# A change to a kernel

A Trainium2 kernel in raw Bass. Each change is traced through the code before it is run; then its result is given, and at the end why.

## The inputs

From the reference program:

~~~python
D_MODEL = 1024
BATCH = 1
SEQ = 1024
DEPTH = 1
DEC_BATCH = 8
DEC_SEQ = 1
PAST_LEN = 2048
PAGE_SIZE = 128
MLA_HEADS = 8
MLA_Q_RANK = 256
MLA_KV_RANK = 128
MLA_NOPE_DIM = 64
MLA_ROPE_DIM = 32
MLA_V_DIM = 64
MLA_LATENT = MLA_KV_RANK + MLA_ROPE_DIM
DIL_PATTERNS = ((128, 1), (512, 4), (2048, 16))
DIL_GROUP_HEADS = 4
DIL_HEADS = DIL_GROUP_HEADS * len(DIL_PATTERNS)
DIL_HEAD_DIM = 64
D_FF = 2816
ROPE_THETA = 10000.0
RMS_EPS = 1e-6
Q_BLOCK = 128
N_BRANCHES = 2
IN_SPLITS = (MLA_Q_RANK, MLA_KV_RANK, MLA_ROPE_DIM,
             DIL_HEADS * DIL_HEAD_DIM, DIL_HEADS * DIL_HEAD_DIM, DIL_HEADS * DIL_HEAD_DIM,
             N_BRANCHES * D_MODEL)
IN_COLS = sum(IN_SPLITS)
kernel_name = "mla_dilated_gated_macaron_step"
~~~

The reference program's inputs, by name, type and shape:

~~~text
x_prompt: float32 [1, 1024, 1024]
x_sample: float32 [8, 1, 1024]
cache_mla: float32 [1, 160, 128, 160]
cache_win0: float32 [1, 8, 128, 2, 4, 64]
cache_win1: float32 [1, 8, 512, 2, 4, 64]
cache_win2: float32 [1, 8, 2048, 2, 4, 64]
page_table: int32 [8, 16]
norm_ffn1: float32 [1, 1024]
ffn1_w_gate: float32 [1, 1024, 2816]
ffn1_w_up: float32 [1, 1024, 2816]
ffn1_w_down: float32 [1, 2816, 1024]
norm_mix: float32 [1, 1024]
w_in: float32 [1, 1024, 4768]
b_gate: float32 [1, 2048]
mla_q_norm: float32 [1, 256]
mla_kv_norm: float32 [1, 128]
mla_w_uq: float32 [1, 256, 768]
mla_w_uk: float32 [1, 128, 8, 64]
mla_w_uv: float32 [1, 128, 8, 64]
w_o_mla: float32 [1, 512, 1024]
w_o_dil: float32 [1, 256, 1024]
w_out: float32 [1, 1024, 1024]
norm_ffn2: float32 [1, 1024]
ffn2_w_gate: float32 [1, 1024, 2816]
ffn2_w_up: float32 [1, 1024, 2816]
ffn2_w_down: float32 [1, 2816, 1024]
norm_final: float32 [1024]
~~~

## The kernel

This version passes the check below. Parts that the changes do not touch are left out, as marked.

~~~python
from contextlib import ExitStack
import numpy as np
import concourse.bass as bass
from concourse import mybir
F32 = mybir.dt.float32
F32R = mybir.dt.float32r
BF16 = mybir.dt.bfloat16
U16 = mybir.dt.uint16
I32 = mybir.dt.int32
ALU = mybir.AluOpType
ACT = mybir.ActivationFunctionType
AX = mybir.AxisListType.X
P = 128
# ... lines 14 to 16 left out
NS = 8
TOK = SEQ + NS
# ... lines 19 to 27 left out
NG = 3
GH = 4
HD = 64
# ... lines 31 to 33 left out
NPG = PAST // P
LAT = 160
MSCALE = float(96 ** -0.5)
DSCALE = float(HD ** -0.5)
# ... lines 38 to 42 left out
U_MIX = U_GATE + 16
# ... lines 44 to 47 left out
RAW = 2
UW = 1024
PW = 768
G_NORM = [0, 8, 16, 24]
G_Q, G_KV, G_BIAS = 32, 34, 35
N_GAIN = 51
# ... lines 54 to 60 stand in the diff
class Tally:
    def __init__(self, sem):
        self.sem, self.k = sem, 0
    def by(self, instruction):
        instruction.then_inc(self.sem, 1)
        self.k += 1
        return self.k
def build(nc, io):
    with ExitStack() as ctx:
# ... lines 70 to 73 left out
        rope_m = sb("rope_m", [P, TOK])
# ... lines 75 to 97 left out
        def at(offset, name, shape, dt=F32):
            n = 4
            for s in shape[1:]:
                n *= s
            assert offset % 32 == 0 and offset + n <= ARENA, (name, offset, n)
            return nc.alloc_sbuf_tensor_at(name, shape, dt, offset=base + offset)
# ... lines 104 to 128 left out
        rope_c = at(115616, "rope_c", [P, TOK])
        rope_s = at(119744, "rope_s", [P, TOK])
# ... lines 131 to 162 left out
        kv_d = at(115616, "kv_d", [P, NG, NS, 512])
        q_b = at(164768, "q_b", [P, NS, NG * 256])
        qk_d = at(189344, "qk_d", [P, 2, NG, 256])
        u_d = at(73984, "u_d", [NS * GH, 3, NG * HD])
        n_d = at(76288, "n_d", [NS * GH, 16])
        qk_n = at(76352, "qk_n", [NS * GH, NG * HD])
        s_d = at(77120, "s_d", [P, NG, NS * GH])
# ... lines 170 to 175 stand in the diff
        gprobs = at(49152, "gprobs", [P, 2, 1024])
        gprobsT = at(57344, "gprobsT", [P, 2, 1024])
        rec = at(65536, "rec", [P, NREC, 264])
        recs = at(123872, "recs", [P, NG, 8, 264])
        wgt = at(25344, "wgt", [P, NG, 8, 4])
        dsum = at(25728, "dsum", [P, 2, 8, 4])
# ... lines 182 to 190 left out
        ps = ctx.enter_context(nc.psum_tensor("ps", [P, 8, 512], F32))
# ... lines 192 to 276 left out
        qd_landed = sem("qd_landed")
        dd_pe = sem("dd_pe")
        dd_v = sem("dd_v")
        dd_act = sem("dd_act")
# ... lines 281 to 290 left out
        go_kept = sem("go_kept")
# ... lines 292 to 319 left out
        def add_square(eng, V, q, t, m):
# ... lines 321 to 331 left out
            V.tensor_tensor(acc[:, tile(t)], other, sq[:, e % 4, 0:w], ALU.add).then_inc(acc_done, 1)
# ... lines 333 to 337 left out
        def group_tile(g, n):
            s, per = STRIDE[g], SEQ // P // STRIDE[g]
            first = n // per + (n % per) * P * s
            return slice(first, first + (P - 1) * s + 1, s)
# ... lines 342 to 358 left out
        assert len(PT_GROUPS) == 24
# ... lines 360 to 369 left out
        def filler(S):
            i, s = divmod(S, 16)
            j = None
            first = 4 if i == 0 else 0
            if i < 3 and first <= s < first + 10:
                j = 10 * (i + 1) + s - first
# ... lines 376 to 385 left out
        DM_QABS, DM_SN, DM_NEG, DM_S_NEW, DM_RDEN, DM_NEW_T, DM_SCALED, DM_OLAT = 1, 3, (6, 12), (7, 15), (9, 17), (14, 18), 20, 21
        DMP_QABS, DMP_SN, DMP_NEW_T, DMP_OLAT_T, DMP_OS = 1, 2, (3, 4), 5, 6
        DMA_ROPE, DMA_EXP, DMA_OS = 4, (6, 8), (9, 10)
        def latent_slot(b):
            return (b + NS // 2) % NS
        GSTEPS = [(g, n) for g in range(NG) for n in range(8)]
# ... lines 392 to 399 stand in the diff
        block = ctx.enter_context(nc.Block())
        @block.sync
        def _(sp):
            def load_unit(n, s):
                sp.dma_start(raw[:, s], io["wstream"][bass.ds(n, 1)].rearrange("a p c -> p (a c)")
                             ).then_inc(w_landed[s], 16)
            def shift_window(g, first, n):
                src = win_in[g][:, bass.ds(first + 1, n)].rearrange("b w k h e -> b w (k h e)")
                dst = win_out[g][:, bass.ds(first, n)].rearrange("b w k h e -> b w (k h e)")
                sp.dma_start(dst, src).then_inc(win_copied, 16)
            def load_x(t, chunks=slice(0, KD), landed=None):
                sp.dma_start(x[:, chunks, tile(t)], io["xT"].rearrange("m p t -> p m t")[:, chunks, tile(t)]
# ... lines 412 to 414 left out
            sp.dma_start(ones[:], io["ones"]).then_inc(norm_const_landed, 16)
            sp.dma_start(gains[:], io["gains"]).then_inc(norm_const_landed, 16)
# ... lines 417 to 420 left out
            for dst, src in ((ident, "ident"), (identb.bitcast(U16), "identb"), (masks.bitcast(U16), "masks"),
                             (rope_m, "rope_m"), (rope_c, "rope_c"), (rope_s, "rope_s"), (seq_mask, "seq_mask"),
                             (pages, "pages")):
                sp.dma_start(dst[:], io[src]).then_inc(const_landed, 16)
# ... lines 425 to 427 left out
            for part in ((0, N2A), (N2A, N2)):
# ... lines 429 to 433 left out
                if part[0] == 0:
                    sp.wait_ge(down_evac, 2 + 24 * NPAIR)
                    sp.dma_start(io["x_mid"], x[:].rearrange("p m t -> p (m t)")).then_inc(x_kept, 16)
# ... lines 437 to 443 left out
            sp.dma_start(pw_raw[:], io["pairw"][0]).then_inc(pw_landed, 16)
            sp.wait_ge(proj_ready, 96)
            for p in range(4):
                if p < 3:
                    sp.wait_ge(pw_split, p + 1)
                    sp.dma_start(pw_raw[:], io["pairw"][p + 1]).then_inc(pw_landed, 16)
                if p == 2:
                    sp.wait_ge(pj_ready, 40)
                with sp.Fori(0, NPG) as j:
                    for k in range(2):
                        page = sp.value_load(pages[0:1, bass.ds(2 * j + (2 * NPG * p + k), 1)], min_val=0,
                                             max_val=io["cache_mla"].shape[1] - 1)
                        sp.dma_start(latn[:, bass.ds(2 * j + (NPG * latent_slot(2 * p) + k), 1), :],
                                     io["cache_mla"][0, bass.ds(page, 1)].rearrange("a p c -> p a c")
                                     ).then_inc(latn_landed[p], 16)
            sp.wait_ge(om_done, OM_MLA)
            def load_group(g):
                sp.dma_start(q_g[g % 2][:], io["q_T"][g].rearrange("c p t -> p c t")).then_inc(g_landed[g % 2], 16)
                sp.dma_start(k_g[g % 2][:], io["k_T"][g].rearrange("c p t -> p c t")).then_inc(g_landed[g % 2], 16)
                s = STRIDE[g]
                sp.dma_start(v_g[g % 2][:].rearrange("p (r b) c -> p r b c", r=s),
                             io["v_nat"][:, g * 256:(g + 1) * 256].rearrange("(b p r) c -> p r b c", p=P, r=s)
# ... lines 466 to 470 left out
            load_group(0)
            sp.wait_ge(snat_stored, 16 * 10)
            sp.wait_ge(latn_read, NS)
            for b in range(NS):
                sp.dma_start(q_b[:, b], io["q_nat"][b:b + 1].to_broadcast([P, NG * 256])).then_inc(kvd_landed[b], 16)
# ... lines 476 to 485 stand in the diff
                    sp.wait_ge(rec_stored[k], 16 * (3 if g == 2 else 2))
                sp.dma_start(recs[:, g], io["rec"][g].rearrange("(n p) c -> p n c", p=P)).then_inc(recs_landed, 16)
            for s, (g, n) in enumerate(GSTEPS):
                sp.wait_ge(go_kept, s + 1)
                if s == 8:
                    load_group(2)
                if s == DD_LAST + 6:
                    sp.wait_ge(dd_v, N_DDV)
                    for unit in (U_MIX, U_MIX + 1):
                        load_unit(unit, unit % RAW)
                sp.dma_start(io["rec"][g][group_tile(g, n)], rec[:, s % NREC]).then_inc(rec_stored[s % NREC], 16)
                if s == DD_LAST + 7:
                    load_records(0)
                    load_records(1)
                if s == DD_LAST + 8:
                    for m in range(EARLY):
                        sp.dma_start(gate_a[m][:], io["gates"][m]).then_inc(ga_landed, 16)
# ... lines 503 to 511 left out
            for m in range(KD):
                for t in range(NT):
# ... lines 514 to 516 left out
                    sp.dma_start(sgt[:, j % 2, :, 0:TILES[t][1]],
                                 io["gates"].rearrange("(a m) p t -> m p a t", a=2)[m][:, :, tile(t)]
# ... lines 519 to 525 left out
                sp.dma_start(x[:, m], io["x_mid"][:, m * TOK:(m + 1) * TOK]).then_inc(x_back, 16)
            first = U_MIX + RAW + KD
            with sp.Fori(0, N1) as i:
                for k in range(4):
                    sp.wait_ge(split_done, 4 * i + (first + k - RAW + 1))
                    load_unit(4 * i + (first + k), (first + k) % RAW)
                shift_window(1, i * ROWS1, ROWS1)
            shift_window(0, 0, GROUPS[0][0] - 1)
            first += 4 * N1
            n_loop = (N_UNIT - first) // 4
            with sp.Fori(0, n_loop) as i:
                for k in range(4):
                    sp.wait_ge(split_done, 4 * i + (first + k - RAW + 1))
                    load_unit(4 * i + (first + k), (first + k) % RAW)
            for n in range(first + 4 * n_loop, N_UNIT):
                sp.wait_ge(split_done, n - RAW + 1)
                load_unit(n, n % RAW)
            for t in range(NT):
                sp.wait_ge(xn_done, 3 * 24 + KD * (t + 1))
                sp.dma_start(io["yT"].rearrange("m p t -> p m t")[:, :, tile(t)], x[:, :, tile(t)]
# ... lines 546 to 550 left out
        def _(pool):
            def split_unit(n, s, landed, used, to=None):
# ... lines 553 to 556 left out
                nc.gpsimd.tensor_tensor(hi, raw[:, s % RAW], zero[:].to_broadcast([P, UW]),
                                        ALU.add).then_inc(w_hi_done, 1)
# ... lines 559 to 571 left out
            def split_units(first, end):
                with pool.Fori(first // RING, end // RING) as i:
                    for k in range(RING):
                        split_unit(RING * i + k, k, 32 * i + 16 * (k // RAW + 1), RING * i + k - RING + 1)
            def split_straight(first, end):
                for n in range(first, end):
# ... lines 578 to 597 left out
            for i in range(4):
# ... lines 599 to 601 left out
                nc.gpsimd.tensor_tensor(pw_hi[:], pw_raw[:], zero[:].to_broadcast([P, PW]),
                                        ALU.add).then_inc(pw_hi_done, 1)
# ... lines 604 to 614 left out
            for b in range(NS):
                pool.wait_ge(kvd_landed[b], 64)
                if b >= 2:
                    pool.wait_ge(dd_v, b - 1)
# ... lines 619 to 626 left out
        def _(pe):
            mm = nc.tensor.matmul
# ... lines 629 to 632 left out
            def norm(q, t):
# ... lines 634 to 636 left out
                mm(ps[:, t, 0:TILES[t][1]], ones[:], acc[:, tile(t)], start=True, stop=True).then_inc(ss_ready, 1)
# ... lines 638 to 792 left out
            def projection(j, bank):
# ... lines 794 to 796 left out
                if e < 2:
                    half = slice(512 * e, 512 * e + 512)
# ... lines 799 to 885 left out
            def latents_T(u):
# ... lines 887 to 896 left out
                first = latent_slot(b) * NPG + 4 * k
                for j in range(4):
                    nc.tensor.transpose(ps[:, 4 + u % 2, j * P:(j + 1) * P], latn[:, first + j, 0:P], ident[:])
                nc.tensor.transpose(ps[:, 6 + u % 2, 0:P], kr_nat[:, b, k * P:(k + 1) * P], ident[:]
                                    ).then_inc(lt_ready, 1)
            def decode_scores(quad):
# ... lines 903 to 912 left out
                for q in range(4):
                    mm(ps[32 * q:32 * q + 32, k, :], qabs[:, 4 * r + q], lt[:, (4 * quad + q) % 8],
                       start=True, stop=False, skip_group_check=True)
                for i in range(4):
                    for q in range(4):
                        last = mm(ps[32 * q:32 * q + 32, k, i * P:(i + 1) * P], q_rope[:, i, 4 * r + q],
                                  krT[:, (4 * quad + q) % 8], start=False, stop=i == 3, skip_group_check=True)
# ... lines 920 to 940 left out
            def decode_values(r):
# ... lines 942 to 947 left out
                for j in range(-1, NPG):
                    for q in range(4):
                        rows = slice(32 * q, 32 * q + 32)
                        if j < 0:
                            last = mm(ps[rows, bank, 0:P], s_newT[:, r, rows], ckv_nat[:], start=True, stop=False,
                                      skip_group_check=True)
                        else:
                            last = mm(ps[rows, bank, 0:P], dprobsT[:, r, j, rows],
                                      latn[:, latent_slot(4 * r + q) * NPG + j, 0:P], start=False, stop=j == NPG - 1,
                                      skip_group_check=True)
# ... lines 958 to 963 left out
            for h in range(MH):
                last = mm(ps[:, 0, h * NS:(h + 1) * NS], wukT[:, h * P:(h + 1) * P], qs_all[0:64, h],
# ... lines 966 to 971 left out
            for r in range(2):
                mm(ps[:, 1, r * NS:(r + 1) * NS], qabs[:, 4 * r:4 * r + 4].rearrange("p b h -> p (b h)"), ckv_s[:],
                   start=True, stop=False)
                last = mm(ps[:, 1, r * NS:(r + 1) * NS],
# ... lines 976 to 991 left out
            for h in range(MH):
                last = mm(ps[(h % 2) * 64:(h % 2) * 64 + 64, 3 + h % 2, (h // 2) * NS:(h // 2 + 1) * NS],
                          wuv[:, h * 64:(h + 1) * 64], olat[:, :, h], start=True, stop=True)
            dm.by(last)
            assert dm.k == DMP_OS
            dd = Tally(dd_pe)
            def dsampled(s):
                if s == DD_T:
                    pe.wait_ge(dd_v, N_DDS)
                    for g in range(NG):
                        last = nc.tensor.transpose(DD_S[g], s_d[:, g], ident[:])
                    dd.by(last)
# ... lines 1004 to 1028 stand in the diff
                    pe.wait_ge(g_landed[g % 2], 48 * (g // 2 + 1))
                if s >= 2:
                    pe.wait_ge(gp_done, s - 1)
                two = prev_tile(g, n)
                w = 2 * P if two else P
                k0 = (n - 1 if two else n) * P
                mask = masks[:, 0:2 * P] if two else masks[:, 2 * P:3 * P] if g == 2 else masks[:, P:2 * P]
                for j in (0, 2, 1, 3):
# ... lines 1037 to 1039 left out
                    mm(out, q_g[g % 2][rows, h // 2, n * P:(n + 1) * P], k_g[g % 2][rows, h // 2, k0:k0 + w],
                       start=j % 2 == 0, stop=False, skip_group_check=True)
                for half in range(2):
                    out = ps[:, 2 * (s % 2) + half, :].rearrange("p (j c) -> p j c", j=2)[:, :, 0:w]
                    last = mm(out, identb[:], mask.unsqueeze(1).to_broadcast([P, 2, w]), start=False, stop=True,
                              skip_group_check=True)
                last.then_inc(gs_ready, 1)
            def gtransposes(s):
# ... lines 1048 to 1050 left out
                for half in range(2):
                    if s >= 1:
                        pe.wait_ge(gT_odd if half else gT_even, s)
                    for j in range(2 * half, 2 * half + 2):
                        for k in range(2 if two else 1):
                            c = 256 * (j % 2) + k * P
                            last = nc.tensor.transpose(ps[:, 4 + half, c:c + P],
                                                       gprobs[:, s % 2, 256 * j + k * P:256 * j + k * P + P], ident[:])
                    last.then_inc(gT_ready, 1)
            def gvalues(s):
                g, n = GSTEPS[s]
                two = prev_tile(g, n)
                pe.wait_ge(gT_even, s + 1)
# ... lines 1064 to 1070 stand in the diff
                    for k in range(2 if two else 1):
                        kt = n - 1 + k if two else n
                        last = mm(ps[:, 6 + s % 2, j * HD:(j + 1) * HD],
                                  gprobsT[:, s % 2, 256 * j + k * P:256 * j + k * P + P],
                                  v_g[g % 2][:, kt, h * HD:(h + 1) * HD], start=k == 0, stop=k == (1 if two else 0))
                last.then_inc(go_ready, 1)
            pe.wait_ge(om_done, OM_ALL)
            gscores(0)
            for s in range(24):
                if s < 23:
                    gscores(s + 1)
                dsampled(s)
# ... lines 1083 to 1095 left out
            for j in range(NT * EARLY):
# ... lines 1097 to 1099 left out
                if j == 0:
                    pe.wait_ge(gT_even, 24)
                    pe.wait_ge(gT_odd, 24)
                    pe.wait_ge(go_kept, 24)
# ... lines 1104 to 1106 left out
            for half in range(2):
                pe.wait_ge(cb_v, N_CBW + 5 * (half + 1))
                for c in range(2):
                    for n in range(4):
                        last = nc.tensor.transpose(ps[:, 2 * c + half, n * P:(n + 1) * P],
                                                   comb[:, 0, 4 * half + n, c * P:(c + 1) * P], ident[:])
# ... lines 1113 to 1156 left out
        def _(act):
            A = nc.scalar.activation
            def square(q, t, m, have):
# ... lines 1160 to 1164 left out
                A(sq[:, e % 4, 0:TILES[t][1]], x[:, m, tile(t)], ACT.Square).then_inc(sq_done, 1)
            def root(q, t):
# ... lines 1167 to 1169 left out
                A(rstd[:, tile(t)], ps[:, t, 0:TILES[t][1]], ACT.Sqrt, bias=eps[:], scale=1.0 / D
                  ).then_inc(std_done, 1)
            def upper(q, t, m):
                if q < 3:
                    e = KD * t + m
                    act.wait_ge(xn_done, 24 * q + e + 1)
                    A(u_hi[:, m, tile(t)], xn[:, e % 3, 0:TILES[t][1]], ACT.Copy).then_inc(u_hi_done, 1)
# ... lines 1177 to 1218 left out
            def hidden(f, c, par, p):
                for t in range(NT):
# ... lines 1221 to 1225 left out
                    A(silu[:, b, 0:w], ps[:, t, 0:w], ACT.Silu).then_inc(silu_done, 1)
# ... lines 1227 to 1229 left out
                    A(h_hi[:, par, c, tile(t)], h32[:, b, 0:w], ACT.Copy).then_inc(h_hi_done, 1)
# ... lines 1231 to 1246 left out
            for t in range(NT):
                for c in range(2):
                    act.wait_ge(proj_ready, 2 * t + c + 1)
                    A(cq[:, c, tile(t)], ps[:, 3 * c + t, 0:TILES[t][1]], ACT.Copy).then_inc(act_read, 1)
            for c in range(2, N_CHUNK):
                if c == 3:
                    continue
                for t in range(NT):
# ... lines 1255 to 1257 left out
                    if c == 2:
                        A(ckv[:, tile(t)], ps[:, bank, 0:w], ACT.Copy).then_inc(act_read, 1)
# ... lines 1260 to 1272 left out
            def store_v(i):
                act.wait_ge(v_evac, i + 1)
                if i < 8:
                    act.dma_start(io["v_nat"][i * P:(i + 1) * P], v_stage[:, i % 2]).then_inc(v_stored[i % 2], 16)
                    return
                for g in range(NG):
                    src = v_stage[120:128, i % 2, g * 256:(g + 1) * 256]
                    act.dma_start(io["v_rows"].rearrange("(b h) (g e) -> b g h e", h=GH, g=NG)[:, g],
                                  src.rearrange("b (h e) -> b h e", h=GH)).then_inc(v_stored[i % 2], 16)
# ... lines 1282 to 1286 left out
            for k in range(3):
                act.wait_ge(stored[k], 16 * 4)
                A(stage[:, k], cq[:, k] if k < 2 else ckv[:], ACT.Square).then_inc(small_sq, 1)
# ... lines 1290 to 1303 left out
            act.dma_start(io["ckv_T"], ckv[:]).then_inc(lat_stored, 16)
            act.dma_start(io["kr_T"], kr[64:96, :]).then_inc(lat_stored, 16)
            act.wait_ge(snat_evac, 3)
            nat = samp_nat[:].rearrange("b (g w) p -> b g (w p)", g=NG)
            act.dma_start(io["q_nat"].rearrange("b (g c) -> b g c", g=NG), nat[:, :, 0:256]).then_inc(snat_stored, 16)
            for g in range(NG):
                act.dma_start(win_out[g][:, GROUPS[g][0] - 1, 0].rearrange("b h e -> b (h e)"), nat[:, g, 256:512]
                              ).then_inc(snat_stored, 16)
                for name, c in (("q_rows", 0), ("k_rows", 256)):
                    act.dma_start(io[name].rearrange("(b h) (g e) -> b g h e", h=GH, g=NG)[:, g],
                                  nat[:, g, c:c + 256].rearrange("b (h e) -> b h e", h=GH)).then_inc(snat_stored, 16)
            act.wait_ge(x_kept, 16)
            for k in range(2):
                A(cq_hi[:, k], cq[:, k], ACT.Copy).then_inc(c_hi_done, 1)
            A(ckv_hi[:], ckv[:], ACT.Copy).then_inc(c_hi_done, 1)
            act.wait_ge(c_ready, 2)
            def rope_rows(par, h, r):
                A(kT[par][h][r:r + 32], kr[64:96, 0:SEQ], ACT.Copy).then_inc(kT_rope, 1)
# ... lines 1322 to 1324 left out
            A(ckv_s[:], ckv[:, SEQ:TOK], ACT.Copy).then_inc(kT_rope, 1)
            A(kr_s[:], kr[64:96, SEQ:TOK], ACT.Copy).then_inc(kT_rope, 1)
            P0 = 3 * N_CHUNK
            A0 = n_act_read(15, 2)
            for i in range(4):
                for k in range(4):
# ... lines 1331 to 1335 left out
                    for t in range(NT):
                        w = TILES[t][1]
                        act.wait_ge(proj_ready, 12 * i + (P0 + 3 * k + t + 1))
                        A(stage[:, slot, tile(t)], ps[:, 3 * (k % 2) + t, 0:w], ACT.Sigmoid,
                          bias=bias_col[:, k % 2:k % 2 + 1]).then_inc(act_read, 1)
# ... lines 1341 to 1343 left out
            def projected(j):
# ... lines 1345 to 1349 left out
                if e < 2:
                    A(kT[i % 2][0][0:64, 512 * e:512 * e + 512], ps[0:64, bank, :], ACT.Copy).then_inc(pj_act, 1)
                elif e < 8:
                    h, t = divmod(e - 2, NT)
                    A(qT[i % 2][h][0:64, tile(t)], ps[0:64, bank, 0:TILES[t][1]], ACT.Copy).then_inc(pj_act, 1)
                else:
                    A(v_pair[i % 2][:, 0:4], ps[:, bank, :].rearrange("p (n e) -> p n e", n=4), ACT.Copy
                      ).then_inc(pj_act, 1)
            def exponential(S):
# ... lines 1359 to 1363 left out
                A(probs[S % 2][:, 0:w], ps[:, 2 * (S % 2):2 * (S % 2) + 2, :].rearrange("p a c -> p (a c)")[:, 0:w],
                  ACT.Exp, bias=st_negm[:, S % 8:S % 8 + 1], scale=MSCALE,
                  accum_out=st_den[:, S % 8:S % 8 + 1]).then_inc(probs_done, 1)
            def copy_probs(S):
# ... lines 1368 to 1370 left out
                for gr in GROUP_OF[s]:
# ... lines 1372 to 1375 left out
                    A(probsT[k % 2][:, h, a:a + w, (n % 2) * P:(n % 2) * P + P],
                      ps[:, 4 + gr % 2, 0:w * P].rearrange("p (k c) -> p k c", k=w), ACT.Copy
                      ).then_inc(pT_odd if gr % 2 else pT_even, 1)
            def keep_om(k):
# ... lines 1380 to 1387 left out
                A(om_hi[:, i, g * 256:(g + 1) * 256], ps[:, OM_BANK[k], 0:256], ACT.Copy
# ... lines 1389 to 1407 left out
            act.dma_start(wukT[:], io["wukT"]).then_inc(dec_landed, 16)
            act.dma_start(wuv[:], io["wuv"]).then_inc(dec_landed, 16)
# ... lines 1410 to 1414 left out
            for i in range(4):
                da.by(A(q_rope[32 * i:32 * i + 32, i, :, 0:MH].rearrange("p b h -> p h b"), qs_all[64:96], ACT.Copy))
            def latents_copy(u):
# ... lines 1418 to 1420 left out
                if u % 2:
                    A(lt[:, u % 8], ps[:, 4 + u % 2, :], ACT.Copy).then_inc(lt_act, 1)
                else:
                    A(krT[:, u % 8], ps[:, 6 + u % 2, 0:P], ACT.Copy).then_inc(lt_act, 1)
            def decode_exp(r):
                act.wait_ge(dm_v, DM_NEG[r])
                da.by(A(dprobs[:, r], ps[:, 0:4, :].rearrange("p a c -> p (a c)"), ACT.Exp,
                        bias=s_stat[:, r, 3:4], scale=MSCALE, accum_out=s_stat[:, r, 4:5]))
                n = da.by(A(s_stat[:, r, 5:6], s_stat[:, r, 0:1], ACT.Exp, bias=s_stat[:, r, 3:4], scale=MSCALE))
                assert n == DMA_EXP[r]
            def probs_copy(e):
                r, g = divmod(e, 4)
                act.wait_ge(dT_ready, e + 1)
                A(dprobsT[:, r, 4 * g:4 * g + 4], ps[:, 4 + e % 2, :].rearrange("p (j c) -> p j c", j=4), ACT.Copy
# ... lines 1435 to 1443 left out
            probs_copy(5)
            probs_copy(7)
            act.wait_ge(dm_pe, DMP_OS)
            da.by(A(om_hi[0:64, :, SEQ:TOK], ps[0:64, 3, 0:32].rearrange("p (k b) -> p k b", k=4), ACT.Copy))
            da.by(A(om_hi[64:128, :, SEQ:TOK], ps[64:128, 4, 0:32].rearrange("p (k b) -> p k b", k=4), ACT.Copy))
            dda = Tally(dd_act)
# ... lines 1450 to 1458 stand in the diff
                two = prev_tile(*GSTEPS[s])
                act.wait_ge(gT_ready, 2 * s + 2)
                w = 256 if two else P
                A(gprobsT[:, s % 2, 512:1024].rearrange("p (j c) -> p j c", j=2)[:, :, 0:w],
# ... lines 1463 to 1469 stand in the diff
                for j in range(GH):
                    last = A(gprobs[:, s % 2, 256 * j:256 * j + w],
                             ps[:, 2 * (s % 2) + j // 2, 256 * (j % 2):256 * (j % 2) + w], ACT.Exp,
                             bias=rec[:, s % NREC, 256 + j:257 + j], scale=DSCALE,
                             accum_out=rec[:, s % NREC, 260 + j:261 + j])
# ... lines 1475 to 1480 stand in the diff
            for k in range(4):
                half, c = divmod(k, 2)
                act.wait_ge(oa_ready, k + 1)
                A(od_hi[:, c, half * 512:half * 512 + 512], ps[:, 2 * c + half, :], ACT.Copy).then_inc(od_hi_done, 1)
            A(od_hi[:, :, SEQ:TOK], osd[:], ACT.Copy).then_inc(od_hi_done, 1)
            for j in range(NT * KD):
                m, t = divmod(j, NT)
                act.wait_ge(merged, j + 1)
                A(m_hi[:, m, tile(t)], m32[:, j % 3, 0:TILES[t][1]], ACT.Copy).then_inc(m_hi_done, 1)
# ... lines 1490 to 1493 left out
        def _(dve):
# ... lines 1495 to 1550 left out
            def add_down_block(p, j, m, t):
                dve.wait_ge(down_ready, 24 * p + (j + 2))
                V.scalar_tensor_tensor(x[:, m, tile(t)], ps[:, 6 + j % 2, 0:TILES[t][1]], 0.5, x[:, m, tile(t)],
                                       ALU.mult, ALU.add).then_inc(down_evac, 1)
# ... lines 1555 to 1557 left out
            def ffn(w):
# ... lines 1559 to 1561 left out
                with dve.Fori(0, (NPAIR - 1) // 2) as i:
                    for half in range(2):
                        p = 2 * i + (p0 + half)
                        hidden(4 * i + (f0 + 2 + 2 * half), 0, 1 - half)
                        hidden(4 * i + (f0 + 3 + 2 * half), 1, 1 - half, lambda: add_down_block(p, 0, 0, 0))
# ... lines 1567 to 1572 left out
            for c in range(3, N_CHUNK):
                for t in range(NT):
# ... lines 1575 to 1577 left out
                    if c == 3:
# ... lines 1579 to 1581 left out
                        kt.by(V.tensor_tensor(rot[r, t % 2, 0:w], ps[0:32, bank, 0:w], rope_m[0:32, tile(t)], ALU.mult))
                        n = kt.by(V.tensor_tensor(swapped[r, t % 2, 0:w], ps[32:64, bank, 0:w], rope_m[32:64, tile(t)],
# ... lines 1584 to 1642 left out
            def projected(j):
# ... lines 1644 to 1650 left out
                elif e < 8:
                    h, t = divmod(e - 2, NT)
                    V.tensor_tensor(qT[i % 2][h][64:128, tile(t)], ps[64:128, bank, 0:TILES[t][1]],
                                    rope_m[64:128, tile(t)], ALU.mult).then_inc(pj_dve, 1)
# ... lines 1655 to 1661 left out
            def row_max(S):
# ... lines 1663 to 1665 left out
                V.tensor_reduce(st_max[:, S % 8:S % 8 + 1],
                                ps[:, 2 * (S % 2):2 * (S % 2) + 2, :].rearrange("p a c -> p (a c)")[:, 0:w],
                                axis=AX, op=ALU.max).then_inc(max_done, 1)
# ... lines 1669 to 1671 left out
            def scale(S):
# ... lines 1673 to 1689 left out
            for S in range(N_MLA):
                if S < N_MLA - 1:
                    row_max(S + 1)
                scale(S)
# ... lines 1694 to 1701 left out
            V.tensor_tensor(qabs[:].rearrange("p b h -> p (b h)"), zero[:].to_broadcast([P, NS * 32]),
                            zero[:].to_broadcast([P, NS * 32]), ALU.add).then_inc(q_zeroed, 1)
            V.tensor_tensor(q_rope[:].rearrange("p i b h -> p (i b h)"), zero[:].to_broadcast([P, NS * P]),
                            zero[:].to_broadcast([P, NS * P]), ALU.add).then_inc(q_zeroed, 1)
            V.tensor_copy(samp[64:96, 0:MH], qs_all[96:128]).then_inc(qs_kept, 1)
            dve.wait_ge(qs_kept, 9)
            V.tensor_tensor(qs_all[64:96], qs_all[64:96], samp[64:96, 0:MH], ALU.add).then_inc(qs_kept, 1)
# ... lines 1709 to 1716 left out
            def decode_max(r):
                dve.wait_ge(dsc_ready, 4 * r + 4)
                n = dv.by(V.tensor_reduce(s_stat[:, r, 1:2], ps[:, 0:4, :].rearrange("p a c -> p (a c)"), axis=AX,
# ... lines 1720 to 1724 left out
                assert n == DM_NEG[r], n
            def decode_den(r):
                dve.wait_ge(dm_act, DMA_EXP[r])
                n = dv.by(V.tensor_scalar(s_new[:, r], seq_mask[:, r], s_stat[:, r, 5:6], None, ALU.mult))
                assert n == DM_S_NEW[r], n
                n = dv.by(V.tensor_tensor(s_stat[:, r, 6:7], s_stat[:, r, 4:5], s_stat[:, r, 5:6], ALU.add))
# ... lines 1731 to 1737 left out
            def new_kept(r):
# ... lines 1739 to 1742 left out
                assert n == DM_NEW_T[r], n
# ... lines 1744 to 1759 left out
            n = dv.by(V.tensor_reduce(s_stat[:, :, 0], s_tmp[:], axis=AX, op=ALU.add))
            assert n == DM_SN
# ... lines 1762 to 1781 left out
            assert n == DM_OLAT, n
# ... lines 1783 to 1785 left out
                V.tensor_tensor(om_lo[r, :, SEQ:TOK], ps[r, 3 + k, 0:32].rearrange("p (k b) -> p k b", k=4),
                                om_hi[r, :, SEQ:TOK].bitcast(F32), ALU.subtract).then_inc(om_done, 1)
            d = Tally(dd_v)
            def dsampled(s):
                if s < NS:
                    dve.wait_ge(dd_pool, s + 1)
# ... lines 1792 to 1798 stand in the diff
                                         op=ALU.add))
# ... lines 1800 to 1815 stand in the diff
                    n = d.by(V.tensor_scalar(n_d[:, 0:3], n_d[:, 10:13], n_d[:, 15:16], None, ALU.mult))
                    dve.wait_ge(dd_v, n)
                    for g in range(NG):
                        d.by(V.tensor_scalar(diag_d[:, g], ident[0:32, 0:32], n_d[:, g:g + 1], None, ALU.mult))
                    n = d.by(V.tensor_scalar(p_d[:], p_d[:], n_d[:, 15:16], None, ALU.mult))
# ... lines 1821 to 1834 stand in the diff
                w = 256 if two else P
                dve.wait_ge(gs_ready, s + 1)
                if s >= NREC:
                    dve.wait_ge(rec_stored[s % NREC], 16 * (s // NREC))
                V.tensor_reduce(st_max[:, 4 * (s % 2):4 * (s % 2) + 4],
                                ps[:, 2 * (s % 2):2 * (s % 2) + 2, :].rearrange("p a (j c) -> p (a j) c", j=2)[:, :, 0:w],
                                axis=AX, op=ALU.max).then_inc(gmax_done, 1)
                dve.wait_ge(gmax_done, s + 1)
                V.tensor_scalar(rec[:, s % NREC, 256:260], st_max[:, 4 * (s % 2):4 * (s % 2) + 4], -DSCALE, None, ALU.mult
                                ).then_inc(gneg_done, 1)
            def gkeep(s):
                dve.wait_ge(go_ready, s + 1)
                V.tensor_copy(rec[:, s % NREC, 0:256], ps[:, 6 + s % 2, 0:256]).then_inc(go_kept, 1)
# ... lines 1848 to 1854 left out
            for s in range(24):
# ... lines 1856 to 1860 left out
                dsampled(s)
# ... lines 1862 to 1886 left out
            n = c.by(V.tensor_tensor(dsum[:, 0], recs[:, 0, :, 260:264], recs[:, 1, :, 260:264], ALU.add))
            dve.wait_ge(cb_v, n)
            n = c.by(V.tensor_tensor(dsum[:, 1], dsum[:, 0], recs[:, 2, :, 260:264], ALU.add))
# ... lines 1890 to 1895 left out
            assert n == N_CBW, n
            j = 4
            for half in range(2):
                part = slice(4 * half, 4 * half + 4)
                for g in range(NG):
                    n = c.by(V.tensor_tensor(comb[:, min(g, 1), part].rearrange("p n (j e) -> p n j e", j=GH),
                                             recs[:, g, part, 0:256].rearrange("p n (j e) -> p n j e", j=GH),
                                             wgt[:, g, part].unsqueeze(3).to_broadcast([P, 4, GH, HD]), ALU.mult))
                    if g > 0:
                        dve.wait_ge(cb_v, n)
                        n = c.by(V.tensor_tensor(comb[:, 0, part], comb[:, 0, part], comb[:, 1, part], ALU.add))
# ... lines 1907 to 1910 left out
            for k in range(4):
                half, c = divmod(k, 2)
                dve.wait_ge(od_hi_done, k + 1)
                cols = slice(half * 512, half * 512 + 512)
                V.tensor_tensor(od_lo[:, c, cols], ps[:, 2 * c + half, :], od_hi[:, c, cols].bitcast(F32), ALU.subtract
# ... lines 1916 to 1924 left out
            for j in range(NT * KD):
# ... lines 1926 to 1942 left out
                V.tensor_tensor(m32[:, j % 3, 0:w], y_mla, gated[:, 0:w], ALU.add).then_inc(merged, 1)
# ... lines 1944 to 1946 left out
            for j in range(NT * KD):
# ... lines 1948 to 1951 left out
                V.tensor_tensor(x[:, m, tile(t)], ps[:, 6 + j % 2, 0:TILES[t][1]], x[:, m, tile(t)], ALU.add
# ... lines 1953 to 1959 left out
def order(g):
    return np.arange(SEQ).reshape(-1, STRIDE[g]).T.reshape(-1)
def weight_stream(w):
# ... lines 1963 to 1986 left out
    kr = np.concatenate([w_in[:, c_kr:c_q], w_in[:, c_kr + 16:c_q], w_in[:, c_kr:c_kr + 16],
                         np.zeros((D, 64), w_in.dtype)], axis=1)
# ... lines 1989 to 1998 left out
    w_dil = w["w_o_dil"][0].reshape(GH, HD, D)[SLOT_HEAD].reshape(GH * HD, D)
    for m in range(KD):
        cols = slice(m * P, m * P + P)
        units.append(np.concatenate([down_cols(w["w_o_mla"][0], cols), down_cols(w_dil, cols),
                                     np.zeros((P, 256), w_dil.dtype)], axis=1))
# ... lines 2004 to 2006 left out
    return np.stack(units)
def pair_weights(w):
    uq = w["mla_w_uq"][0].reshape(256, MH, 96)
    uk, uv = w["mla_w_uk"][0], w["mla_w_uv"][0]
    uq = np.concatenate([uq, uq[:, :, 80:96], uq[:, :, 64:80]], axis=2)
    out = []
    for p in range(MH // 2):
        q = [uq[k * P:(k + 1) * P, 2 * p + h] for h in range(2) for k in range(2)]
        out.append(np.concatenate(q + [uk[:, 2 * p], uk[:, 2 * p + 1], uv[:, 2 * p], uv[:, 2 * p + 1]], axis=1))
    return np.stack(out)
def bf16_bits(a):
    return (a.astype(np.float32).view(np.uint32) >> 16).astype(np.uint16)
def tables():
    pos = np.concatenate([np.arange(SEQ), np.full(NS, PAST)]).astype(np.float32)
    def angles(dim):
        half = dim // 2
        inv = np.power(np.float32(10000.0), -np.arange(half, dtype=np.float32) * np.float32(2.0) / np.float32(dim))
        a = (pos[None, :] * inv[:, None].astype(np.float32)).astype(np.float32)
        return np.cos(a), np.sin(a)
    c, s = angles(HD)
    rope_c = np.concatenate([c, c, c, c])
    rope_s = np.concatenate([-s, s, -s, s])
    c, s = angles(32)
    rope_m = np.concatenate([c, c, -s, s] * 2)
    i, j = np.arange(P)[:, None], np.arange(P)[None, :]
    seen = np.concatenate([j >= i, j <= i, (j <= i) & ((i - j) % 2 == 0)], axis=1)
# ... lines 2033 to 2040 stand in the diff
SCRATCH = {
    "q_T": (NG, 2, P, SEQ), "gates": (16, P, TOK), "x_mid": (P, KD * TOK), "rec": (NG, SEQ, 264), "q_nat": (NS, NG * 256),
    "q_rows": (NS * GH, NG * HD), "k_rows": (NS * GH, NG * HD), "v_rows": (NS * GH, NG * HD),
}
OUTPUTS = {
    "yT": (KD, P, TOK), "k_T": (NG, 2, P, SEQ), "v_nat": (SEQ, NG * 256), "ckv_T": (P, TOK), "kr_T": (32, TOK),
    "win0_out": (NS, 128, 2, GH, HD), "win1_out": (NS, 512, 2, GH, HD), "win2_out": (NS, 2048, 2, GH, HD),
}
def kernel(**inputs):
    import concourse.bacc as bacc
    from concourse.bass_utils import run_bass_kernel_spmd
    w = {k: np.asarray(v) for k, v in inputs.items()}
    xs = np.concatenate([w["x_prompt"].reshape(SEQ, D), w["x_sample"].reshape(NS, D)])
    def cols(v):
        return v.reshape(-1, P).T
    arrays = {
# ... lines 2057 to 2059 left out
        "gains": np.concatenate([cols(w[k]) for k in ("norm_ffn1", "norm_mix", "norm_ffn2", "norm_final",
                                                      "mla_q_norm", "mla_kv_norm", "b_gate")], axis=1),
# ... lines 2062 to 2068 left out
    arrays = {k: np.ascontiguousarray(v) for k, v in arrays.items()}
    nc = bacc.Bacc("TRN2", target_bir_lowering=False, num_devices=1)
    io = {}
    for name, a in arrays.items():
        io[name] = nc.dram_tensor(f"in_{name}", a.shape, mybir.dt.from_np(a.dtype), kind="ExternalInput").ap()
    for name, shape in SCRATCH.items():
        io[name] = nc.dram_tensor(f"scratch_{name}", shape, F32, kind="Internal").ap()
    for name, shape in OUTPUTS.items():
        io[name] = nc.dram_tensor(f"out_{name}", shape, F32, kind="ExternalOutput").ap()
    build(nc, io)
    r = run_bass_kernel_spmd(nc, [{f"in_{k}": v for k, v in arrays.items()}], core_ids=[0])
    out = {name: np.asarray(r.results[0][f"out_{name}"]) for name in OUTPUTS}
    y = out["yT"].reshape(D, TOK).T
    rows = np.concatenate([out["ckv_T"], out["kr_T"]]).T
    wins = []
    for g, (win, _) in enumerate(GROUPS):
        k = np.empty((SEQ, 256), np.float32)
# ... lines 2086 to 2088 left out
        kv = np.stack([k[SEQ - keep:].reshape(keep, GH, HD), v[SEQ - keep:].reshape(keep, GH, HD)], axis=1)
# ... lines 2090 to 2093 left out
~~~

## The check

Each version is built for the chip and then run in the instruction-level simulator with its race detector on. The run must end, and the outputs must be finite and agree with the reference within bounds. A version can fail by a data race, a semaphore race, a deadlock, NaN or inf, wrong values, a read of memory that it has not written, or a refusal by the build. The simulator fills memory that was never written with NaN and refuses most reads of bytes that still belong to an earlier tile. The race detector takes semaphore waits and drains, with what follows from them, as order. Queue order serves between TensorE's matmuls and transposes, except in the row-tile case below; on another engine it does not order a compute instruction's write after an earlier compute instruction's read, whatever the distance. It also counts as data races, when nothing orders them, two engines on one PSUM bank and 32-partition quadrant, reads included; two matmuls from different row tiles of one tiling mode into one bank and quadrant; and two Pool instructions in which different Q7 cores both read or both write the same 16 partitions, the cores being counted from each operand's start partition. A wait on an engine's compute instruction covers its earlier compute instructions. Most reads of SBUF or PSUM bytes last written under another tensor's name are refused, padding included.

## Change 1, to the kernel above

~~~diff
--- before.py
+++ after.py
@@ -54,7 +54,7 @@
 N_DDS = NS + 2
 N_DDX = N_DDS + 5
 N_DDP = N_DDX + 7
-N_DDV = N_DDP + 5
+N_DDV = N_DDP + 7
 N_CBW = 12
 EARLY = 3
 NREC = 8
@@ -170,6 +170,8 @@
         p_d = at(77504, "p_d", [NS * GH, NG, P])
         pT_d = at(79040, "pT_d", [P, NG, NS * GH])
         diag_d = at(79424, "diag_d", [NS * GH, NG, NS * GH])
+        own_row = at(79808, "own_row", [P, 2, NS * GH])
+        o_d = at(80064, "o_d", [P, 2, 256])
         q_g = [at(24576 * s, f"q_g{s}", [P, 2, SEQ]) for s in range(2)]
         k_g = [at(24576 * s + 8192, f"k_g{s}", [P, 2, SEQ]) for s in range(2)]
         v_g = [at(24576 * s + 16384, f"v_g{s}", [P, 8, 256]) for s in range(2)]
@@ -392,8 +394,8 @@
         V_SLOT = [U_V % RING, (U_V + 1) % RING, (U_V + 2) % RING, (U_V + 3) % RING]
         def by_sequence(z):
             return z.rearrange("p (b x) -> p b x", x=136)[:, :, 0:MH].rearrange("p b h -> p h b")
-        DD_N, DD_T, DD_X, DD_P, DD_LAST = 8, 9, 10, 11, 12
-        DD_PARTS = {DD_LAST: range(0, 3), DD_LAST + 2: range(3, 6), DD_LAST + 4: range(6, NS)}
+        DD_N, DD_T, DD_X, DD_P, DD_LAST = 8, 9, 10, 12, 13
+        DD_OWN = DD_LAST + 3
         DD_S = [ps[0:32, 6, 256:384], ps[0:32, 6, 384:512], ps[0:32, 7, 256:384]]
         win_in = [io["cache_win0"], io["cache_win1"], io["cache_win2"]]
         win_out = [io["win0_out"], io["win1_out"], io["win2_out"]]
@@ -476,10 +478,11 @@
                 for g, (w, d) in enumerate(GROUPS):
                     sp.dma_start(kv_d[:, g, b], win_in[g][b].rearrange("(i d) k h e -> d i (k h e)", d=d)[0]
                                  ).then_inc(kvd_landed[b], 16)
-                if b == 1:
+                if b == 4:
                     sp.wait_ge(om_done, OM_ALL)
                     for k, name in enumerate(("q_rows", "k_rows", "v_rows")):
                         sp.dma_start(u_d[:, k], io[name]).then_inc(qd_landed, 16)
+                    sp.dma_start(own_row[:], io["own_row"]).then_inc(qd_landed, 16)
                     load_group(1)
             def load_records(g):
                 for k in range(NREC):
@@ -1004,25 +1007,32 @@
                 if s == DD_P:
                     pe.wait_ge(dd_v, N_DDP)
                     for g in range(NG):
-                        last = nc.tensor.transpose(ps[:, 6, 256 + g * 32:256 + (g + 1) * 32], p_d[:, g],
+                        last = nc.tensor.transpose(ps[:, 7, 256 + g * 32:256 + (g + 1) * 32], p_d[:, g],
                                                    ident[0:32, 0:32])
                     dd.by(last)
-                if s in DD_PARTS:
+                if s in (DD_LAST, DD_LAST + 1):
                     pe.wait_ge(go_kept, s - 2)
                     pe.wait_ge(dd_v, N_DDP + 1)
-                    first, end = GH * DD_PARTS[s][0], GH * (DD_PARTS[s][-1] + 1)
-                    for h in range(2):
-                        for g in range(NG):
-                            mm(ps[64 * h:64 * h + 64, 7, 384 + first:384 + end], u_d[:, 2, g * HD:(g + 1) * HD],
-                               diag_d[:, g, first:end], start=g == 0, stop=False, skip_group_check=True)
-                    for b in DD_PARTS[s]:
-                        for c in range(2):
-                            r = b * GH + 2 * c
+                    r = s - DD_LAST
+                    for g in range(NG):
+                        for q in range(4):
+                            last = mm(ps[32 * q:32 * q + 32, 6 + r, 256:512], pT_d[:, g],
+                                      kv_d[:, g, 4 * r + q, 256:512], start=g == 0, stop=g == NG - 1,
+                                      skip_group_check=True)
+                    dd.by(last)
+                if s == DD_OWN:
+                    pe.wait_ge(go_kept, s - 2)
+                    pe.wait_ge(dd_v, N_DDP + 3)
+                    for c in range(2):
+                        out = ps[:, 7, 256 + 32 * c:288 + 32 * c]
+                        for h in range(2):
                             for g in range(NG):
-                                last = mm(ps[:, 7, 384 + r:386 + r], kv_d[:, g, b, 256 + c * P:256 + (c + 1) * P],
-                                          pT_d[:, g, r:r + 2], start=False, stop=g == NG - 1, skip_group_check=True)
-                    if b == NS - 1:
-                        dd.by(last)
+                                mm(out[64 * h:64 * h + 64], u_d[:, 2, g * HD:(g + 1) * HD], diag_d[:, g],
+                                   start=g == 0, stop=False, skip_group_check=True)
+                        for r in range(2):
+                            last = mm(out, o_d[:, r, c * P:(c + 1) * P], own_row[:, r], start=False, stop=r == 1,
+                                      skip_group_check=True)
+                    dd.by(last)
             def gscores(s):
                 g, n = GSTEPS[s]
                 if n == 0:
@@ -1064,7 +1074,11 @@
                 pe.wait_ge(gT_odd, s + 1)
                 if s >= 2:
                     pe.wait_ge(go_kept, s - 1)
-                if s == DD_LAST + 5:
+                if s in (DD_T, DD_T + 1):
+                    pe.wait_ge(dd_v, N_DDS + 2)
+                if s in (DD_LAST + 1, DD_LAST + 2):
+                    pe.wait_ge(dd_v, N_DDP + 1 + s - DD_LAST)
+                if s == DD_OWN + 1:
                     pe.wait_ge(dd_v, N_DDV)
                 for j in range(GH):
                     h = SLOT_HEAD[j]
@@ -1450,9 +1464,8 @@
             def dsampled(s):
                 if s == DD_X:
                     act.wait_ge(dd_v, N_DDX)
-                    for g in range(NG):
-                        dda.by(A(p_d[:, g], DD_S[g], ACT.Exp, bias=n_d[:, 5:6], scale=DSCALE,
-                                 accum_out=n_d[:, 6 + g:7 + g]))
+                    pd = p_d[:].rearrange("p g c -> p (g c)")
+                    dda.by(A(pd, pd, ACT.Exp, bias=n_d[:, 5:6], scale=DSCALE, accum_out=n_d[:, 8:9]))
                     dda.by(A(n_d[:, 10:13], n_d[:, 0:3], ACT.Exp, bias=n_d[:, 5:6], scale=DSCALE,
                              accum_out=n_d[:, 9:10]))
             def gcopy_odd(s):
@@ -1463,7 +1476,6 @@
                   ps[:, 5, :].rearrange("p (j c) -> p j c", j=2)[:, :, 0:w], ACT.Copy).then_inc(gT_odd, 1)
             act.wait_ge(om_done, OM_ALL)
             for s in range(24):
-                dsampled(s)
                 two = prev_tile(*GSTEPS[s])
                 w = 256 if two else P
                 act.wait_ge(gneg_done, s + 1)
@@ -1475,6 +1487,7 @@
                 last.then_inc(gp_done, 1)
                 if s > 0:
                     gcopy_odd(s - 1)
+                dsampled(s)
             gcopy_odd(23)
             act.wait_ge(cb_v, 3)
             A(wgt[:], wgt[:], ACT.Exp).then_inc(cb_act, 1)
@@ -1792,7 +1805,7 @@
                     d.by(V.tensor_reduce(s_d[:, :, s * GH:(s + 1) * GH],
                                          qk_d[:, s % 2].rearrange("p g (h e) -> p g h e", h=GH), axis=AX, op=ALU.add))
                 if s == DD_N:
-                    dve.wait_ge(qd_landed, 16 * 3)
+                    dve.wait_ge(qd_landed, 16 * 4)
                     n = d.by(V.tensor_tensor(qk_n[:], u_d[:, 0], u_d[:, 1], ALU.mult))
                     dve.wait_ge(dd_v, n)
                     d.by(V.tensor_reduce(n_d[:, 0:3], qk_n[:].rearrange("p (g e) -> p g e", g=NG), axis=AX,
@@ -1800,16 +1813,18 @@
                     assert d.k == N_DDS
                 if s == DD_X - 1:
                     dve.wait_ge(dd_pe, 1)
-                    for g in range(NG):
-                        d.by(V.tensor_reduce(n_d[:, 3 + g:4 + g], DD_S[g], axis=AX, op=ALU.max))
-                    dve.wait_ge(dd_v, d.k)
-                    n = d.by(V.tensor_reduce(n_d[:, 13:14], n_d[:, 0:6], axis=AX, op=ALU.max))
+                    d.by(V.tensor_copy(p_d[:, 0:2].rearrange("p g c -> p (g c)"), ps[0:32, 6, 256:512]))
+                    n = d.by(V.tensor_copy(p_d[:, 2], DD_S[2]))
+                    dve.wait_ge(dd_v, n)
+                    n = d.by(V.tensor_reduce(n_d[:, 3:4], p_d[:].rearrange("p g c -> p (g c)"), axis=AX, op=ALU.max))
+                    dve.wait_ge(dd_v, n)
+                    n = d.by(V.tensor_reduce(n_d[:, 13:14], n_d[:, 0:4], axis=AX, op=ALU.max))
                     dve.wait_ge(dd_v, n)
                     n = d.by(V.tensor_scalar(n_d[:, 5:6], n_d[:, 13:14], -DSCALE, None, ALU.mult))
                     assert n == N_DDX, n
                 if s == DD_P - 1:
-                    dve.wait_ge(dd_act, 4)
-                    n = d.by(V.tensor_reduce(n_d[:, 14:15], n_d[:, 6:10], axis=AX, op=ALU.add))
+                    dve.wait_ge(dd_act, 2)
+                    n = d.by(V.tensor_reduce(n_d[:, 14:15], n_d[:, 8:10], axis=AX, op=ALU.add))
                     dve.wait_ge(dd_v, n)
                     n = d.by(V.reciprocal(n_d[:, 15:16], n_d[:, 14:15]))
                     dve.wait_ge(dd_v, n)
@@ -1821,14 +1836,20 @@
                     assert n == N_DDP, n
                 if s == DD_LAST - 1:
                     dve.wait_ge(dd_pe, 2)
-                    d.by(V.tensor_copy(pT_d[:].rearrange("p g r -> p (g r)"), ps[:, 6, 256:256 + NG * 32]))
-                if s == DD_LAST + 4:
-                    dve.wait_ge(dd_pe, 3)
+                    d.by(V.tensor_copy(pT_d[:].rearrange("p g r -> p (g r)"), ps[:, 7, 256:256 + NG * 32]))
+                if s in (DD_LAST + 1, DD_LAST + 2):
+                    r = s - DD_LAST - 1
+                    dve.wait_ge(dd_pe, 3 + r)
+                    n = d.by(V.tensor_copy(o_d[:, r], ps[:, 6 + r, 256:512]))
+                    assert n == N_DDP + 2 + r, n
+                if s == DD_OWN:
+                    dve.wait_ge(dd_pe, 5)
                     for h in range(GH):
                         j = SLOT_HEAD.index(h)
                         half = 64 * (h % 2)
                         n = d.by(V.tensor_copy(osd[64 * (j % 2):64 * (j % 2) + 64, j // 2],
-                                               ps[half:half + 64, 7, 384:416].rearrange("p (b h) -> p h b", h=GH)[:, h]))
+                                               ps[half:half + 64, 7, 256 + 32 * (h // 2):288 + 32 * (h // 2)
+                                                  ].rearrange("p (b h) -> p h b", h=GH)[:, h]))
                     assert n == N_DDV, n
             def gmax(s):
                 two = prev_tile(*GSTEPS[s])
@@ -2033,8 +2054,10 @@
     masks = np.where(seen, 0.0, -1e30)
     row, group = np.arange(P)[:, None, None], np.arange(2)[None, :, None]
     seq_mask = (4 * group + row // 32 == np.arange(NS)[None, None, :]) & (row % 32 < MH)
+    own = np.arange(NS * GH)[None, None, :]
+    own_row = (row % 32 == own) & (own // GH == 4 * group + row // 32)
     f = np.float32
-    return {"rope_c": rope_c.astype(f), "rope_s": rope_s.astype(f), "rope_m": rope_m.astype(f),
+    return {"own_row": own_row.astype(f), "rope_c": rope_c.astype(f), "rope_s": rope_s.astype(f), "rope_m": rope_m.astype(f),
             "masks": bf16_bits(masks), "seq_mask": seq_mask.astype(f),
             "ident": np.eye(P, dtype=f), "ones": np.ones((P, P), f),
             "identb": bf16_bits(np.eye(P))}
~~~

### Trace

1. Hunks in order.
 - `N_DDV = N_DDP + 7`.
 - New SBUF `own_row` (79808, 256 B) and `o_d` (80064, 2048 B).
 - `DD_P` 12, `DD_LAST` 13, `DD_OWN` 16; `DD_PARTS` gone.
 - SP: the `qd_landed` loads, the `om_done` wait and `load_group(1)` move from b == 1 to b == 4; a fourth `qd_landed` DMA.
 - PE: `p_d` transposes into bank 7; values into banks 6 and 7, columns 256:512; an own-row stage in bank 7, columns 256:320; extra `dd_v` waits in `gvalues`.
 - ACT: one Exp in place on `p_d`; `dsampled` moved to the end of the iteration.
 - DVE: `qd_landed` 64, PSUM copies, new reductions, `o_d` copies, new `osd` source.
 - Host: table `own_row`.

2. Counts. The `DD_X - 1` block has copy, copy, reduce, reduce, scalar: 5, so `N_DDX = N_DDS + 5` holds. The `DD_P - 1` block has reduce, reciprocal, scalar, three `diag_d`, one `p_d`: 7, as before. After it: `pT_d` 1, `o_d` 2 and 3, four `osd`: 7, matching `N_DDV`. `dd_pe` becomes T 1, P 2, values 3 and 4, own 5; the DVE waits 1, 2, `3 + r`, 5. `dd_act` is 2 and the wait is 2. All agree.

3. SBUF bytes. `diag_d` is 3*32*4 = 384 from 79424, ending 79808. `own_row` ends 80064, `o_d` ends 82112. Of the printed tensors none lies there. The tensors placed by lines 131 to 162 are not shown, so this range against them is not decidable from the page.

4. Does moving the `om_done` wait let b = 2, 3, 4 overwrite live decode buffers? These loads go to `kv_d` (115616 to 164768) and `q_b`. The loop follows `sp.wait_ge(latn_read, NS)`, which already admitted b = 0 and 1 of every g before `om_done`. `latn` would be 128*160*4 = 81920 bytes, the right size to cover the span 115616 to 195488, but its offset is left out. No printed buffer is broken; `rope_c` and `rope_s` in that span serve earlier rotations. Progress: `om_done` has no printed dependence on `kvd_landed`.

5. Is `own_row` landed before PE reads it? The DVE at s = 8 waits `qd_landed` 16 * 4, the full total of four DMAs. PE at s = 16 waits `dd_v` N_DDP + 3, which follows that wait. Ordered.

6. Where does `gvalues` stand in the PE loop (lines 1083 onward hidden)? The passing value stage wrote bank 7 at s = 12 after `go_kept` 10, i.e. `gkeep(9)`. That is enough only if `gvalues(11)`, also bank 7, had not been issued; so iteration s issues `gvalues(s-1)`. In that code the ACT read of bank 6 at s = 10 followed only `dd_v` N_DDX, while `gvalues(8)` writes bank 6; its order needs DVE `gkeep(8)` ahead of `dsampled(9)`. So DVE iteration s evidently keeps s-1, then runs `dsampled(s)`. Both are inferences from printed waits.

7. Scores, PE s = 9. Transposes go to banks 6 and 7 after N_DDS. That count stands behind `gkeep(7)`, so both banks are free of DVE reads. `gvalues(8)` then writes bank 6, and DVE `gkeep(8)` waits for it before the copies of `ps[0:32, 6, 256:512]` and `DD_S[2]`. `gvalues(9)` (bank 7) waits N_DDS + 2, which is exactly the second copy; so does `gvalues(10)` for bank 6. Accumulation bits cleared by a `start` leave the score data intact.

8. Exp. `pd` is [32, 384], written by DVE before N_DDX, for which ACT waits. An in-place elementwise activation is legal. The DVE max reads of `p_d` also precede N_DDX. `accum_out` to column 8 and 9; the sum reads `n_d[:, 8:10]`, both written. The max reads `n_d[:, 0:4]`, columns 0:3 from s = 8 and 3 just waited for. Columns 4, 6 and 7 are no longer written; does anything read them? Printed reads are 0:4, 5, 8:10, 10:13 and up. None.

9. Can the moved ACT `dsampled(10)` stall the DVE at s = 11? It follows exp(10) and `gcopy_odd(9)`. These need gmax(10) and PE transposes of step 9, both reachable before DVE `dsampled(11)`. No cycle appears.

10. `pT_d`. PE s = 12 waits N_DDP, behind DVE `gkeep(10)`; bank 7 was last kept by `gkeep(9)`. `gvalues(11)` then writes bank 7, and DVE `gkeep(11)` precedes the copy at s = 12. Next PE use of bank 7 is `dsampled(14)`, after N_DDP + 1. Columns 256:352 sit inside the bank.

11. Values at s = 13, bank 6: `go_kept` 11 is `gkeep(10)`. Each q writes partitions 32q to 32q+31 with K = 128 from partition 0, so one row tile and four column tiles. By the Trainium skill's PSUM page, `start` clears the bits of the bank times the written quadrants only; g = 0 starts each quadrant once and g = 1, 2 add. N = 256 fits. DVE at s = 14 waits `dd_pe` 3, after `gkeep(13)`, while `gvalues(12)` (bank 6) is complete. `gvalues(14)` waits N_DDP + 2: the bank 6 copy.

12. At s = 14, bank 7: `go_kept` 12 is `gkeep(11)`; `gkeep(12)` reads bank 6. `gvalues(13)` follows in bank 7 and DVE reads at s = 15 after `gkeep(14)`. `gvalues(15)` waits N_DDP + 3, that copy. Both halves of `o_d` are filled on all 128 rows.

13. Own stage, s = 16: waits N_DDP + 3 and `go_kept` 14 (`gkeep(13)`). For c = 0, h = 0 starts quadrants 0, 1 and h = 1 starts 2, 3; two K = 128 matmuls then add over all partitions. c = 1 clears bits only after c = 0 has ended. K = 32 and K = 128 operands both start at partition 0, so there are no two row tiles of one mode. `gvalues(15)` writes bank 7 next and is kept before DVE `dsampled(16)`; `gvalues(17)` waits N_DDV.

14. Values. Row 32q + i of `o_d[:, r]` is probability row i against sequence 4r + q. `own_row` is one only where row % 32 = own and own // 4 = 4r + row // 32, so it picks the matching sequence. Column block c holds heads 2c and 2c+1, on partition halves 0 and 64; `osd` reads half `64 * (h % 2)`, columns `256 + 32 * (h // 2)`. Correct. Foreign products are finite times zero. Table shape [128, 2, 32] fits; how `tables()` enters `arrays` is hidden.

15. Deadlock trial: DVE 14 needs `gvalues(13)` (PE 14), which needs nothing new; `gvalues(14)` (PE 15) needs DVE 14; PE 16 needs DVE 15, which needs `gvalues(14)`; `gvalues(17)` (PE 18) needs DVE 16, which needs PE 16. No circle.

16. SP shifts by one. At s = 19 it waits N_DDV; at 20 it reads records into `recs`, over `kv_d`, whose matmuls ended before N_DDV. `rec_stored[4]` now has a third store in flight when 32 is awaited, but DVE `gmax(20)` waited for 32 before `go_kept` 21, so the 32 was full already.

17. Forecast: no fault found. The riskiest new access is the DVE copy of the banks into `o_d` beside `gvalues`; `pe.wait_ge(dd_v, N_DDP + 1 + s - DD_LAST)` closes it, with the inferred loop order. The residue is the unseen placement around 80064 and under `kv_d`. The version should pass.

Verdict before the run: it passes the check (chance of passing: 84 in 100).

### Result

The version passed the check. It also gave the right result on a Trainium2 chip.

## Why change 1 passed

A near version failed with a data race:

~~~text
PsumBankConflict: PSUM bank conflict (core 0): PE WRITE(ps) and the earlier DVE READ(ps) both use PSUM bank 7, partitions 0-31, and nothing orders them: the earlier instruction is DVE instruction #1097 and engine PE is only synchronized with DVE instructions through #1094.
Prior Instruction I-22617 : DVE TensorReduce out=[dt.float32@n_d_120_set+5:[[16, 32], [1, 1]]] in=[dt.float32@ps_set+3840:[[4096, 32], [1, 128]]] op=AluOpType.max axis=AxisListType.X  update:S[dd_v]++1
[cut]
~~~

From that version to this one (the hunks that bear on the fault; 6 others are left out):

~~~diff
--- before.py
+++ after.py
@@ -1075,4 +1075,6 @@
                 if s >= 2:
                     pe.wait_ge(go_kept, s - 1)
+                if s in (DD_T, DD_T + 1):
+                    pe.wait_ge(dd_v, N_DDS + 2)
                 if s in (DD_LAST + 1, DD_LAST + 2):
                     pe.wait_ge(dd_v, N_DDP + 1 + s - DD_LAST)
@@ -1463,7 +1465,6 @@
                 if s == DD_X:
                     act.wait_ge(dd_v, N_DDX)
-                    for g in range(NG):
-                        dda.by(A(p_d[:, g], DD_S[g], ACT.Exp, bias=n_d[:, 5:6], scale=DSCALE,
-                                 accum_out=n_d[:, 6 + g:7 + g]))
+                    pd = p_d[:].rearrange("p g c -> p (g c)")
+                    dda.by(A(pd, pd, ACT.Exp, bias=n_d[:, 5:6], scale=DSCALE, accum_out=n_d[:, 8:9]))
                     dda.by(A(n_d[:, 10:13], n_d[:, 0:3], ACT.Exp, bias=n_d[:, 5:6], scale=DSCALE,
                              accum_out=n_d[:, 9:10]))
@@ -1813,14 +1814,16 @@
                 if s == DD_X - 1:
                     dve.wait_ge(dd_pe, 1)
-                    for g in range(NG):
-                        d.by(V.tensor_reduce(n_d[:, 3 + g:4 + g], DD_S[g], axis=AX, op=ALU.max))
-                    dve.wait_ge(dd_v, d.k)
-                    n = d.by(V.tensor_reduce(n_d[:, 13:14], n_d[:, 0:6], axis=AX, op=ALU.max))
+                    d.by(V.tensor_copy(p_d[:, 0:2].rearrange("p g c -> p (g c)"), ps[0:32, 6, 256:512]))
+                    n = d.by(V.tensor_copy(p_d[:, 2], DD_S[2]))
+                    dve.wait_ge(dd_v, n)
+                    n = d.by(V.tensor_reduce(n_d[:, 3:4], p_d[:].rearrange("p g c -> p (g c)"), axis=AX, op=ALU.max))
+                    dve.wait_ge(dd_v, n)
+                    n = d.by(V.tensor_reduce(n_d[:, 13:14], n_d[:, 0:4], axis=AX, op=ALU.max))
                     dve.wait_ge(dd_v, n)
                     n = d.by(V.tensor_scalar(n_d[:, 5:6], n_d[:, 13:14], -DSCALE, None, ALU.mult))
                     assert n == N_DDX, n
                 if s == DD_P - 1:
-                    dve.wait_ge(dd_act, 4)
-                    n = d.by(V.tensor_reduce(n_d[:, 14:15], n_d[:, 6:10], axis=AX, op=ALU.add))
+                    dve.wait_ge(dd_act, 2)
+                    n = d.by(V.tensor_reduce(n_d[:, 14:15], n_d[:, 8:10], axis=AX, op=ALU.add))
                     dve.wait_ge(dd_v, n)
                     n = d.by(V.reciprocal(n_d[:, 15:16], n_d[:, 14:15]))
~~~

The easiest place to break is the score read at `DD_X - 1`. PE puts the scores in banks 6 and 7, and `gvalues(9)` writes bank 7 again one iteration later.

In the kernel before the change the three reductions had no wait of their own. ACT ran `dsampled(10)`, with its wait for `N_DDX`, before `gcopy_odd(9)`, so PE's `pe.wait_ge(gT_odd, s + 1)` in `gvalues(9)` carried the order. The change moves ACT's `dsampled(s)` behind that copy, and the cover is gone.

The near version has the move without a new wait. Its message names the DVE reduction into `n_d` column 5 from `ps` element 3840 = 7 * 512 + 256, which is `DD_S[2]`, instruction #1097; PE was synchronized only through #1094. The PE write is cut off; likely it is `gvalues(9)`.

Here `pe.wait_ge(dd_v, N_DDS + 2)` holds `gvalues(9)` until both copies into `p_d` have finished, and maximum and Exp then read only SBUF. Moving the Exp to `p_d` also removes ACT's direct read of the two banks; the new wait together with the old Exp was not run.

The message and the check give the rule: two engines on one bank and 32-partition quadrant need an order. The Trainium skill's PSUM page says the hardware does not arbitrate such accesses and raises an error.

The trace in hindsight. The forecast was right. Step 7 decided it: `N_DDS + 2` is exactly the second copy, and `gvalues(9)` waits for it before writing bank 7. 

Step 9 examined the moved ACT block for a stall alone and did not list the `gT_odd` order that the move removes. Step 17 ranked the `o_d` copies as riskiest; the near run points to the score read.

Step 6 inferred the places of `gvalues` and `gkeep` from waits, because the loop lines are left out; steps 7, 10 to 13 and 15 rest on it. Steps 3 and 4 left the arena layout open. The pass settles, for the simulator, that the new tensors and the earlier loads meet no live buffer.

To carry over. When a block with a semaphore wait moves behind another instruction of the same engine, list which other engine's waits on that instruction carried its order, and check that each PSUM bank reused afterwards still has an order, through another wait or one of its own.
